# A change to a kernel

A Trainium2 kernel in Tile. Each change is traced through the code before it is run; then its result is given, and at the end why.

## The inputs

From the reference program:

~~~python
D_MODEL = 1024
BATCH = 1
SEQ = 2048
DEPTH = 1
CHUNK = 64
Q_BLOCK = 128
DIFF_HEADS = 4
DIFF_HEAD_DIM = 64
DIFF_V_DIM = 2 * DIFF_HEAD_DIM
DIFF_WIDTH = DIFF_HEADS * DIFF_V_DIM
RET_HEADS = 4
RET_KEY_DIM = 64
RET_V_DIM = 128
RET_WIDTH = RET_HEADS * RET_V_DIM
MIX_WIDTH = DIFF_WIDTH + RET_WIDTH
D_FF = 2816
CONV_WIDTH = 3
EPS = 1e-6
IN_SPLIT = (DIFF_HEADS * 2 * DIFF_HEAD_DIM, DIFF_HEADS * 2 * DIFF_HEAD_DIM, DIFF_WIDTH,
            RET_HEADS * RET_KEY_DIM, RET_HEADS * RET_KEY_DIM, RET_WIDTH, RET_WIDTH)
IN_WIDTH = sum(IN_SPLIT)
kernel_name = "hymba_style_diffattn_retention_convffn"
_first_inputs = setup_inputs
_narrow_inputs = setup_inputs
_drawn_inputs = setup_inputs
def setup_inputs(seed: int = 0) -> dict:
    key = jax.random.key(seed)
    ks = jax.random.split(key, 20)
    nrm = lambda k, shape, s: jax.random.normal(k, shape, jnp.float32) * s
    L = DEPTH
    return {
        "x": nrm(ks[0], (BATCH, SEQ, D_MODEL), 1.0),
        "norm_mix_g": 1.0 + nrm(ks[1], (L, D_MODEL), 0.02),
        "w_in": nrm(ks[2], (L, D_MODEL, IN_WIDTH), D_MODEL ** -0.5),
        "lambda_q1": nrm(ks[3], (L, DIFF_HEAD_DIM), 0.1),
        "lambda_k1": nrm(ks[4], (L, DIFF_HEAD_DIM), 0.1),
        "lambda_q2": nrm(ks[5], (L, DIFF_HEAD_DIM), 0.1),
        "lambda_k2": nrm(ks[6], (L, DIFF_HEAD_DIM), 0.1),
        "diff_subln_g": 1.0 + nrm(ks[7], (L, DIFF_V_DIM), 0.02),
        "ret_gn_g": 1.0 + nrm(ks[8], (L, RET_WIDTH), 0.02),
        "w_out": nrm(ks[9], (L, MIX_WIDTH, D_MODEL), MIX_WIDTH ** -0.5),
        "norm_ffn_g": 1.0 + nrm(ks[10], (L, D_MODEL), 0.02),
        "w_up": nrm(ks[11], (L, D_MODEL, 2 * D_FF), D_MODEL ** -0.5),
        "conv_w": nrm(ks[12], (L, CONV_WIDTH, D_FF), CONV_WIDTH ** -0.5),
        "conv_b": nrm(ks[13], (L, D_FF), 0.02),
        "w_down": nrm(ks[14], (L, D_FF, D_MODEL), D_FF ** -0.5),
        "final_norm_g": 1.0 + nrm(ks[15], (D_MODEL,), 0.02),
    }
def setup_inputs(seed=0):
    import zlib
    import numpy as np
    out = dict(_first_inputs(seed))
    spreads = {}
    factors = {'lambda_q1': 3.863,
     'lambda_k1': 2.802,
     'lambda_q2': 8.0,
     'diff_subln_g': 5.207,
     'ret_gn_g': 7.732,
     'norm_ffn_g': 4.268,
     'conv_b': 6.111,
     'final_norm_g': 2.862}
    for name, (base, spread) in spreads.items():
        noise = np.random.default_rng([zlib.crc32(name.encode()), seed]).standard_normal(out[name].shape)
        drawn = base * np.exp(spread * noise) if base else spread * noise
        out[name] = __import__('jax').numpy.asarray(drawn.astype(out[name].dtype))
    for name, factor in factors.items():
        out[name] = (out[name] * factor).astype(out[name].dtype)
    return out
def setup_inputs(seed=0):
    out = dict(_narrow_inputs(seed))
    wider = {'lambda_q2': 11.7, 'diff_subln_g': 3.31, 'ret_gn_g': 3.36, 'final_norm_g': 3.22}
    for name, times in wider.items():
        mean = out[name].mean()
        out[name] = (mean + times * (out[name] - mean)).astype(out[name].dtype)
    return out
def setup_inputs(seed=0):
    import zlib
    import numpy as np
    out = dict(_drawn_inputs(seed))
    spreads = {}
    factors = {'lambda_q2': 8.0}
    for name, (base, spread) in spreads.items():
        noise = np.random.default_rng([zlib.crc32(name.encode()), seed]).standard_normal(out[name].shape)
        drawn = base * np.exp(spread * noise) if base else spread * noise
        out[name] = __import__('jax').numpy.asarray(drawn.astype(out[name].dtype))
    for name, factor in factors.items():
        out[name] = (out[name] * factor).astype(out[name].dtype)
    return out
~~~

## The kernel

This version passes the check below. Parts that the changes do not touch are left out, as marked.

~~~python
import math
from contextlib import ExitStack
import concourse.bass as bass
import concourse.tile as tile
from concourse import mybir
from concourse.masks import make_identity
from concourse._compat import with_exitstack
F32 = mybir.dt.float32
F32R = mybir.dt.float32r
AF = mybir.ActivationFunctionType
ALU = mybir.AluOpType
PSUM = bass.MemoryType.PSUM
DRAM = bass.MemoryType.DRAM
P = 128
S = 2048
D = 1024
KD = D // P
W = 512
NTG = S // W
DFF = 2816
NC_FF = DFF // P
H = 4
HALF = 1024
EPS = 1e-6
SLOPE = [2.0 ** (-8.0 * (h + 1) / H) for h in range(H)]
LAM_INIT = 0.8 - 0.6 * math.exp(-0.3 * 0)
P0_SHIFT = 11.0 * math.log(2.0)
BIG = 1.0e30
SQ_CLAMP = 2.0 ** 64 - 2.0 ** 40
SQ_SCALE = 2.0 ** -20
SUM_LIMIT = (2.0 ** 128 - 2.0 ** 105) * SQ_SCALE * SQ_SCALE
def f32(ap):
    return ap.bitcast(F32)
@with_exitstack
def block_kernel(ctx: ExitStack, tc: tile.TileContext, x, norm_mix_g, w_in, lq1, lk1, lq2, lk2,
# ... lines 36 to 42 left out
    dram = ctx.enter_context(tc.tile_pool(name="dram", bufs=1, space=DRAM))
    const = ctx.enter_context(tc.tile_pool(name="const", bufs=1))
    small = ctx.enter_context(tc.tile_pool(name="small", bufs=4))
    qk_s = [[dram.tile([2, P, S], F32, name=f"qk_s{t}_{h}") for h in range(H)] for t in range(2)]
    v_s = [dram.tile([2, S, P], F32, name=f"v_s{h}") for h in range(H)]
    rqk_s = [[dram.tile([P, S], F32, name=f"rqk_s{t}_{p}") for p in range(2)] for t in range(2)]
    rv_s = dram.tile([S, W], F32, name="rv_s")
    rg_s = dram.tile([S, W], F32, name="rg_s")
    o_s = [dram.tile([2, P, S], F32, name=f"o_s{h}") for h in range(2 * H)]
    x1_s = [dram.tile([P, D], F32, name=f"x1_s{j}") for j in range(S // P)]
    ident = const.tile([P, P], F32, name="ident")
    make_identity(nc, ident)
    ones = const.tile([P, P], F32, name="ones")
    nc.vector.memset(ones, 1.0)
    sqone = const.tile([P, 1], F32, name="sqone")
    nc.vector.memset(sqone, SQ_SCALE * SQ_SCALE)
    mhalf = const.tile([P, 8], F32, name="mhalf")
    nc.vector.memset(mhalf, -0.5)
    mone = const.tile([P, 1], F32, name="mone")
    nc.vector.memset(mone, -1.0)
    NV = 2 * KD + 4 * NC_FF + 1
    vecs = const.tile([P, NV], F32, name="vecs")
    def turn_vectors(pool, n):
        v_ps = pool.tile([P, W], F32, name="px")
        nc.tensor.transpose(out=v_ps[:, :P], in_=rows, identity=ident)
        nc.vector.tensor_copy(out=vecs[:, n], in_=v_ps[:, n])
    gmix, gffn = vecs[:, 0:KD], vecs[:, KD:2 * KD]
    cb = vecs[:, 2 * KD:2 * KD + NC_FF]
    cw = vecs[:, 2 * KD + NC_FF:2 * KD + 4 * NC_FF].rearrange("p (j c) -> p j c", j=3)
    def rstd_of(ss, n, scale):
        r = small.tile([P, 8], F32, name="rstd", bufs=4)[:, :n]
        nc.gpsimd.tensor_scalar(out=r, in0=ss, scalar1=scale, scalar2=EPS, op0=ALU.mult, op1=ALU.add)
        nc.gpsimd.tensor_tensor(out=r, in0=r, in1=mhalf[:, :n], op=ALU.pow)
        return r
    def norm_tile(xt, pool):
        ss = small.tile([P, 2], F32, name="ss", bufs=8)
        for j in range(2):
            junk = pool.tile([P, W], F32, name="junk", bufs=1)
            nc.scalar.activation(out=junk, in_=xt[:, j * W:(j + 1) * W], func=AF.Square, accum_out=ss[:, j:j + 1])
        nc.gpsimd.tensor_tensor(out=ss[:, 0:1], in0=ss[:, 0:1], in1=ss[:, 1:2], op=ALU.add)
        return rstd_of(ss[:, 0:1], 1, 1.0 / D)
    def transpose_steps(xts, g, hi, lo, psum):
        def step(k):
            ps = psum.tile([P, W], F32, name="px")
            for t in range(4):
                nc.tensor.transpose(out=ps[:, t * P:(t + 1) * P], in_=xts[t][:, k * P:(k + 1) * P], identity=ident)
            nc.scalar.activation(out=hi[:, k, :], in_=ps, func=AF.Identity, scale=g[:, k:k + 1])
            nc.vector.scalar_tensor_tensor(out=lo[:, k, :], in0=ps, scalar=g[:, k:k + 1], in1=f32(hi[:, k, :]),
                                           op0=ALU.mult, op1=ALU.subtract)
        return [(0.44, lambda k=k: step(k)) for k in range(KD)]
    def split(hi, lo, raw, eng=None):
        nc.scalar.copy(out=hi, in_=raw)
        (eng or nc.gpsimd).tensor_tensor(out=lo, in0=raw, in1=f32(hi), op=ALU.subtract)
    def mm3(ps, sh, sl, mh, ml, start, stop):
        nc.tensor.matmul(out=ps, lhsT=sh, rhs=mh, start=start, stop=False)
        nc.tensor.matmul(out=ps, lhsT=sh, rhs=ml, start=False, stop=False)
        nc.tensor.matmul(out=ps, lhsT=sl, rhs=mh, start=False, stop=stop)
    clock = [0.0]
    waiting = []
    class Later:
        def __init__(self, us, fn):
            self.at, self.fn = clock[0] + us, fn
            waiting.append(self)
        def now(self):
            if self.fn is not None:
                fn, self.fn = self.fn, None
                waiting.remove(self)
                fn()
    def issue(step):
        cost, fn = step
        fn()
        clock[0] += cost
        for w in list(waiting):
            if w.at <= clock[0]:
                w.now()
    def settle():
        while waiting:
            waiting[0].now()
    def run(steps):
        for step in steps:
            issue(step)
    def merge(*streams, soon=None, hold=None):
        total = [sum(c for c, _ in st) + 1e-9 for st in streams]
        if soon:
            total = [f * t for f, t in zip(soon, total)]
        done, at_, led = [0.0] * len(streams), [0] * len(streams), []
        while True:
            left_ = [n for n in range(len(streams)) if at_[n] < len(streams[n])]
            if not left_:
                return
            n = min(left_, key=lambda n: (done[n] + 0.5 * streams[n][at_[n]][0]) / total[n])
            traced = nc.cur_bb.bb.instructions
            start = len(traced)
            issue(streams[n][at_[n]])
            if hold is not None:
                pe = [i for i in traced[start:] if i.engine == mybir.EngineType.PE]
                if pe and n == 0:
                    led.append((clock[0], pe[-1]))
                elif pe and n == len(streams) - 1:
                    while len(led) > 1 and led[1][0] <= clock[0] - hold:
                        led.pop(0)
                    if led and led[0][0] <= clock[0] - hold:
                        tc.add_manual_dep(pe[0], led[0][1].name, mybir.DependencyInfo(
                            mybir.DependencyClass.NoSync, mybir.DependencyReason.DATA), reason="issue order")
            done[n] += streams[n][at_[n]][0]
            at_[n] += 1
    def weave(*streams):
        out_ = []
        total = [sum(c for c, _ in st) + 1e-9 for st in streams]
        done, at_ = [0.0] * len(streams), [0] * len(streams)
        while True:
            left_ = [n for n in range(len(streams)) if at_[n] < len(streams[n])]
            if not left_:
                return out_
            n = min(left_, key=lambda n: (done[n] + 0.5 * streams[n][at_[n]][0]) / total[n])
            out_.append(streams[n][at_[n]])
            done[n] += streams[n][at_[n]][0]
            at_[n] += 1
# ... lines 161 to 163 left out
    ps_m = stage_ctx.enter_context(tc.tile_pool(name="ps_m", bufs=2, space=PSUM, side="right"))
    ps_x = left.enter_context(tc.tile_pool(name="ps_x", bufs=2, space=PSUM))
    stage = stage_ctx.enter_context(tc.tile_pool(name="stage", bufs=4, side="right"))
    hA = right.enter_context(tc.tile_pool(name="hA", bufs=1, side="right"))
    wpool = right.enter_context(tc.tile_pool(name="w_in", bufs=9, side="right"))
    CW = 256
    def load_raw(g, q):
        raw = wpool.tile([P, 2, CW], F32, name="raw", bufs=3)
        nc.sync.dma_start(out=raw, in_=w_in[2 * q * P:2 * (q + 1) * P, g * CW:(g + 1) * CW]
                          .rearrange("(k p) c -> p k c", p=P))
        return raw
    def split_w(raws, g, k, eng):
        a = wpool.tile([P, CW], F32R, name="wh")
        b = wpool.tile([P, CW], F32R, name="wl")
        split(a, b, raws[k // 2][:, k % 2, :], eng)
        if k % 2 == 1 and len(raws) < KD // 2:
            raws.append(load_raw(g, len(raws)))
        return a, b
    def norm_load(tg, xp=None):
        xts = []
        for t in range(4):
            xt = (xp or stage).tile([P, D], F32, name="xt" if xp else "st")
            nc.sync.dma_start(out=xt, in_=x[(tg * 4 + t) * P:(tg * 4 + t + 1) * P, :])
            r = norm_tile(xt, stage)
            nc.vector.tensor_scalar(out=xt, in0=xt, scalar1=r, scalar2=None, op0=ALU.mult)
            xts.append(xt)
        return xts
    def norm_steps(tg, pool, hT, psum=None, xp=None):
        steps = []
        def begin():
            xts = norm_load(tg, xp)
            hi = pool.tile([P, KD, W], F32R, name="hh")
            lo = pool.tile([P, KD, W], F32R, name="hl")
            hT[tg] = (hi, lo)
            steps.extend(transpose_steps(xts, gmix, hi, lo, psum or ps_x))
        begin()
        return steps
    def norm_later(tg):
        d = []
        return [(0.01, lambda: d.extend(norm_steps(tg, hA, hT)))] + \
            [(0.44, lambda k=k: d[k][1]()) for k in range(KD)]
    def store_T(g, tg, c, ps):
        ts = slice(tg * W, (tg + 1) * W)
        st = stage.tile([P, D], F32R, name="st")
        if g >= 6:
            nc.scalar.activation(out=f32(st[:, :W]), in_=ps, func=AF.Identity, scale=1.0 if g == 6 else 0.125)
            nc.sync.dma_start(out=rqk_s[g - 6][c][:, ts], in_=f32(st[:, :W]))
        else:
            h = (g % 2) * 2 + c
            sc = -0.125 / SLOPE[h] if g < 2 else 1.0
            nc.scalar.activation(out=st[:, :W], in_=ps, func=AF.Identity, scale=sc)
            def low():
                nc.vector.scalar_tensor_tensor(out=st[:, W:], in0=ps, scalar=sc, in1=f32(st[:, :W]),
                                               op0=ALU.mult, op1=ALU.subtract)
                nc.sync.dma_start(out=qk_s[g // 2][h][:, :, ts].rearrange("l p t -> p l t"),
                                  in_=f32(st).rearrange("p (l t) -> p l t", l=2))
            Later(1.5, low)
    def store_N(g, tt, ps):
        rows = slice(tt * P, (tt + 1) * P)
        st = stage.tile([P, D], F32R, name="st")
        if g < 6:
            nc.scalar.activation(out=st[:, :CW], in_=ps, func=AF.Identity)
            def low():
                nc.vector.tensor_tensor(out=st[:, CW:2 * CW], in0=ps, in1=f32(st[:, :CW]), op=ALU.subtract)
                for j in range(2):
                    nc.sync.dma_start(out=v_s[2 * (g - 4) + j][:, rows, :].rearrange("l t e -> t l e"),
                                      in_=f32(st[:, :2 * CW]).rearrange("p (l h e) -> p l h e", l=2, h=2)[:, :, j, :])
            Later(1.0, low)
        else:
            if g < 10:
                nc.scalar.activation(out=f32(st[:, :CW]), in_=ps, func=AF.Identity)
            else:
                nc.scalar.activation(out=f32(st[:, :CW]), in_=ps, func=AF.Tanh, scale=0.5)
                nc.vector.scalar_tensor_tensor(out=f32(st[:, :CW]), in0=f32(st[:, :CW]), scalar=1.0, in1=ps,
                                               op0=ALU.add, op1=ALU.mult)
            nc.sync.dma_start(out=(rv_s if g < 10 else rg_s)[rows, (g % 2) * CW:(g % 2 + 1) * CW],
                              in_=f32(st[:, :CW]))
    def project_steps(hT, tgs, order, eng, w=None):
        steps = []
        cur = {"w": w, "next": [], "raw": None}
        def unit_steps(n, g, tg, sub, is_first, is_last):
            isT = g in (0, 1, 2, 3, 6, 7)
            def step(k):
                if n == 0 and is_first and k == 0 and cur["w"] is None:
                    raws = [load_raw(g, 0), load_raw(g, 1)]
                    cur["w"] = [split_w(raws, g, kk, eng) for kk in range(KD)]
                if is_first and k == 0 and n + 1 < len(order):
                    cur["raw"] = [load_raw(order[n + 1], 0), load_raw(order[n + 1], 1)]
                hh, hl = hT[tg]
                if k == 0:
                    cur["ps"] = ps_m.tile([P, W], F32, name="pm")
                wh, wl = cur["w"][k]
                if isT:
                    cs = slice(sub * P, (sub + 1) * P)
                    mm3(cur["ps"], wh[:, cs], wl[:, cs], hh[:, k, :], hl[:, k, :], k == 0, k == KD - 1)
                else:
                    hs = slice(sub * P, (sub + 1) * P)
                    mm3(cur["ps"][:, :CW], hh[:, k, hs], hl[:, k, hs], wh, wl, k == 0, k == KD - 1)
                if is_last and n + 1 < len(order):
                    cur["next"].append(split_w(cur["raw"], order[n + 1], k, eng))
                if k == KD - 1:
                    if isT:
                        store_T(g, tg, sub, cur["ps"])
                    else:
                        store_N(g, tg * 4 + sub, cur["ps"][:, :CW])
                    if is_last:
                        cur["w"], cur["next"] = cur["next"], []
            return [(0.65 if isT else 0.33, lambda k=k: step(k)) for k in range(KD)]
        for n, g in enumerate(order):
            units = [(tg, sub) for tg in tgs for sub in range(2 if g in (0, 1, 2, 3, 6, 7) else 4)]
            for u, (tg, sub) in enumerate(units):
                steps += unit_steps(n, g, tg, sub, u == 0, u == len(units) - 1)
        return steps
    tab = left.enter_context(tc.tile_pool(name="tab", bufs=1))
    rt = left.enter_context(tc.tile_pool(name="rt", bufs=1))
    kv = left.enter_context(tc.tile_pool(name="kv", bufs=2))
    hB_ctx = ExitStack()
    hB = hB_ctx.enter_context(tc.tile_pool(name="hB", bufs=1))
    ps_b = hB_ctx.enter_context(tc.tile_pool(name="ps_b", bufs=4, space=PSUM))
    hT = {}
    xn = hB_ctx.enter_context(tc.tile_pool(name="xn", bufs=5))
    scratch = xn.tile([P, D], F32, name="xt")
    rows = scratch[:, :P]
    nc.vector.memset(rows, 0.0)
    nc.scalar.dma_start(out=rows[0:KD, :], in_=norm_mix_g[0].rearrange("(k p) -> k p", p=P))
    steps0 = norm_steps(0, hA, hT, ps_b)
    turn_vectors(ps_b, slice(0, KD))
    raw0 = [load_raw(6, 0), load_raw(6, 1)]
    w0 = [split_w(raw0, 6, k, nc.vector) for k in range(KD)]
    run(steps0)
    B0 = project_steps(hT, [0, 1], [6, 7, 8, 9, 10, 11, 0, 1, 2, 3, 4, 5], nc.vector, w0)
    merge(norm_steps(1, hB, hT, ps_b, xn), B0[:2 * KD])
    B0 = B0[2 * KD:]
    run(B0[:6 * KD])
    B0 = B0[6 * KD:]
    o = KD
    for src, n in ((norm_ffn_g[0], KD), (conv_b[0], NC_FF), (conv_w[0], NC_FF), (conv_w[1], NC_FF),
                   (conv_w[2], NC_FF), (diff_subln_g[0], 1)):
        nc.sync.dma_start(out=rows[o:o + n, :], in_=src.rearrange("(k p) -> k p", p=P))
        o += n
    turn_vectors(ps_b, slice(KD, NV))
    gsub = const.tile([P, 1], F32, name="gsub")
    nc.gpsimd.tensor_scalar(out=gsub, in0=vecs[:, NV - 1:NV], scalar1=1.0 - LAM_INIT, scalar2=0.0,
                            op0=ALU.mult, op1=ALU.add)
    lam4 = scratch[:, P:P + 256].rearrange("p (j c) -> p j c", j=4)
    for j, l in enumerate((lq1, lk1, lq2, lk2)):
        nc.sync.dma_start(out=lam4[:, j, :], in_=l.broadcast_to([P, 64]))
    lprod = scratch[:, 384:512].rearrange("p (j c) -> p j c", j=2)
    lsum = small.tile([P, 2], F32, name="lsum", bufs=1)
    for j in range(2):
        nc.vector.tensor_tensor(out=lprod[:, j, :], in0=lam4[:, 2 * j, :], in1=lam4[:, 2 * j + 1, :], op=ALU.mult)
        nc.vector.tensor_reduce(out=lsum[:, j:j + 1], in_=lprod[:, j, :], axis=mybir.AxisListType.X, op=ALU.add)
    lexp = small.tile([P, 2], F32, name="lexp", bufs=1)
    nc.scalar.activation(out=lexp, in_=lsum, func=AF.Exp)
    neglam = const.tile([P, 1], F32, name="neglam")
    nc.vector.tensor_tensor(out=neglam, in0=lexp[:, 0:1], in1=lexp[:, 1:2], op=ALU.subtract)
    nc.vector.tensor_scalar(out=neglam, in0=neglam, scalar1=LAM_INIT, scalar2=-1.0,
                            op0=ALU.add, op1=ALU.mult)
    OFF = S - P
    dist = tab.tile([P, S], F32, name="dist")
    pin = tc.keep_in_program_order
    nc.gpsimd.iota(dist, pattern=[[1, S]], base=-OFF, channel_multiplier=-1, allow_small_or_imprecise_dtypes=True)
    pin(nc.scalar.activation(out=dist, in_=dist, func=AF.Abs))
    nc.gpsimd.memset(dist[0:64, OFF + 64:OFF + P], BIG)
    lg = [math.log1p(-2.0 ** (-5 - h)) for h in range(4)]
    ikq = xn.tile([P, D], F32, name="xt")[:, :P]
    nc.gpsimd.iota(ikq, pattern=[[1, P]], base=0, channel_multiplier=-1, allow_small_or_imprecise_dtypes=True)
    pin(nc.scalar.activation(out=ikq, in_=ikq, func=AF.Abs))
    irow = xn.tile([P, D], F32, name="xt")[:, :P]
    nc.gpsimd.iota(irow, pattern=[[1, P]], base=1, channel_multiplier=0, allow_small_or_imprecise_dtypes=True)
    icol = tab.tile([P, 1], F32, name="icol")
    nc.gpsimd.iota(icol, pattern=[[0, 1]], base=127, channel_multiplier=-1, allow_small_or_imprecise_dtypes=True)
    dtab = tab.tile([P, 2, 2, P], F32, name="dtab")
    qdec = tab.tile([P, 2, P], F32, name="qdec")
    kdec = tab.tile([P, 2, 2], F32, name="kdec")
# ... lines 339 to 346 left out
    gn = tab.tile([P, 2, 256], F32, name="gn")
    nc.sync.dma_start(out=gn.rearrange("p a b -> p (a b)"), in_=ret_gn_g.broadcast_to([P, W]))
    qbd = [tab.tile([P, 2, 2, P], F32, name=f"qbd{j}") for j in range(2)]
    for j in range(2):
        nc.gpsimd.memset(qbd[j], 0.0)
    gam = tab.tile([P, 2], F32, name="gam")
    state = [tab.tile([P, P], F32, name=f"state{p}") for p in range(2)]
# ... lines 354 to 361 left out
    ps_q = left.enter_context(tc.tile_pool(name="ps_q", bufs=3, space=PSUM))
    ps_o = left.enter_context(tc.tile_pool(name="ps_o", bufs=1, space=PSUM))
    pools = (kv, left.enter_context(tc.tile_pool(name="sp", bufs=5)),
             left.enter_context(tc.tile_pool(name="at", bufs=2)), left.enter_context(tc.tile_pool(name="ob", bufs=1)), 1)
    def retention_steps(units):
        steps = []
        for p, g in units:
            d = {}
            def load(p=p, g=g, d=d):
                rows = slice(g * 256, (g + 1) * 256)
                cs = slice(p * 256, (p + 1) * 256)
                d["qT"] = qT = rt.tile([P, 2, P], F32, name="rqT")
                nc.sync.dma_start(out=qT, in_=rqk_s[0][p][:, rows].rearrange("d (b t) -> d b t", b=2))
                d["kT"] = kT = rt.tile([P, 2, P], F32, name="rkT")
                nc.sync.dma_start(out=kT, in_=rqk_s[1][p][:, rows].rearrange("d (b t) -> d b t", b=2))
                d["v"] = v = rt.tile([P, 2, 256], F32, name="rv")
                nc.sync.dma_start(out=v, in_=rv_s[rows, cs].rearrange("(b t) e -> t b e", b=2))
                d["sg"] = sg = rt.tile([P, 2, 256], F32, name="rg")
                nc.sync.dma_start(out=sg, in_=rg_s[rows, cs].rearrange("(b t) e -> t b e", b=2))
                nc.vector.scalar_tensor_tensor(out=sg, in0=sg, scalar=0.5, in1=gn[:, p:p + 1, :].broadcast_to([P, 2, 256]),
                                               op0=ALU.mult, op1=ALU.mult)
                for j in range(2):
                    js = slice(j * 64, (j + 1) * 64)
                    nc.scalar.copy(out=qbd[0][js, j], in_=qT[js])
                    nc.vector.tensor_tensor(out=qbd[1][js, j], in0=qT[js],
                                            in1=qdec[js, p:p + 1, :].broadcast_to([64, 2, P]), op=ALU.mult)
            def scores(p=p, d=d):
                kT = d["kT"]
                k_ps = ps_x.tile([P, 2, 2, 64], F32, name="px")
                for b in range(2):
                    nc.tensor.transpose(out=k_ps[:, b].rearrange("p j d -> p (j d)"), in_=kT[:, b, :], identity=ident)
                d["kd"] = kd = rt.tile([P, 2, 2, 64], F32, name="rkd")
# ... lines 394 to 396 left out
                d["aT"] = aT = rt.tile([P, 2, 2, P], F32, name="raT")
                s_ps = ps_x.tile([P, 2, 2, P], F32, name="px")
# ... lines 399 to 401 left out
            def block(b, p=p, d=d):
# ... lines 403 to 405 left out
                u_ps = ps_x.tile([P, P], F32, name="px")
# ... lines 407 to 409 left out
                o_ps = ps_x.tile([P, 2, P], F32, name="px")
# ... lines 411 to 416 left out
                if b == 0:
                    d["y"] = rt.tile([P, 2, 2, P], F32, name="ry")
                y = d["y"]
                mv = small.tile([P, 2, 2], F32, name="mv")
                for j in range(2):
                    st6 = small.tile([P, 6], F32, name="st6")
# ... lines 423 to 425 left out
                def norm():
                    for j in range(2):
                        nc.vector.tensor_scalar(out=y[:, b, j, :], in0=o_ps[:, j, :], scalar1=mv[:, j, 0:1],
                                                scalar2=r[:, j:j + 1], op0=ALU.subtract, op1=ALU.mult)
                d["norm"] = Later(3.0, norm)
            def gate(d=d):
                d["norm"].now()
                yf = d["y"].rearrange("p b j e -> p (b j e)")
                nc.vector.tensor_tensor(out=yf, in0=yf, in1=d["sg"].rearrange("p b e -> p (b e)"), op=ALU.mult)
            def store(p=p, g=g, d=d):
                t_ps = ps_x.tile([P, 2, 2, P], F32, name="px")
# ... lines 437 to 439 left out
                stf = stage.tile([P, D], F32R, name="st")
# ... lines 441 to 443 left out
                def low():
                    nc.vector.tensor_tensor(out=st[:, 1], in0=tv, in1=f32(st[:, 0]), op=ALU.subtract)
                    for j in range(2):
                        nc.sync.dma_start(out=o_s[4 + 2 * p + j][:, :, g * 256:(g + 1) * 256].rearrange("l e t -> e l t"),
                                          in_=f32(st[:, :, j, :]))
# ... lines 449 to 453 left out
    def attention_steps(pools, hs, tbs, ahead):
        kv, sp, at, ob, nob = pools
        nk = (tbs[-1] + 1) * W
        heads, pairs = {}, []
        def load_head(h):
            kst = []
            for i in range(2):
                kt = kv.tile([P, S], F32R, name="kst", bufs=3)[:, :nk]
# ... lines 462 to 466 left out
            for c in range(nk // W):
                for l in range(2):
                    t = kv.tile([P, 4, P], F32R, name="v", bufs=8)
# ... lines 470 to 472 left out
        def load_q(d):
            h, b0 = d["h"], d["b0"]
            d["q"] = []
            for i in range(2):
                for l in range(2):
                    qt = kv.tile([P, 256], F32R, name=f"q{i}{l}")
                    for u in range(2):
                        nc.sync.dma_start(out=f32(qt[u * 64:(u + 1) * 64, :]),
                                          in_=qk_s[0][h][l, i * 64:(i + 1) * 64, b0 * P:b0 * P + 256])
                    d["q"].append(qt)
# ... lines 483 to 487 left out
        def score_steps(n, t):
# ... lines 489 to 494 left out
            def step(i, k0):
                grp = d["grp"]
                if i == 0 and k0 == 0:
                    if t == 0 and d["j"] == 0:
                        grp["sum0"] = small.tile([P, 4], F32, name="sum0")
                        grp["ssum"] = small.tile([P, 4], F32, name="ssum")
# ... lines 501 to 504 left out
                if k0 == 0:
                    if nk > HALF:
                        loc[i] = sp.tile([P, S], F32, name="s")
                    elif i == 0:
                        both = sp.tile([P, S], F32, name="s")
# ... lines 510 to 513 left out
                ps = ps_q.tile([P, W], F32, name="pq")
# ... lines 515 to 517 left out
                m2 = small.tile([P, 1], F32, name="m", bufs=8)
# ... lines 519 to 526 left out
                if i == 0:
                    mb = small.tile([P, 1], F32, name="mb")
# ... lines 529 to 532 left out
                sum1 = small.tile([P, 1], F32, name="sum1")
                nc.scalar.activation(out=s[:, :nkt], in_=s[:, :nkt], func=AF.Exp, bias=m2, scale=-1.0, accum_out=sum1)
                rs1 = small.tile([P, 1], F32, name="rs1")
# ... lines 536 to 541 left out
                def differ(c):
                    cs = slice(c * W, min((c + 1) * W, nkt))
                    nc.vector.scalar_tensor_tensor(out=s0[:, cs], in0=s1[:, cs], scalar=rs1, in1=s0[:, cs],
                                                   op0=ALU.mult, op1=ALU.add)
# ... lines 546 to 548 left out
        def value_steps(n):
            d = pairs[n]
            nb = d["b0"] + 2
            loc = {}
            def turn(kp):
                for t in range(2):
                    for later in d["a"][t][1][:kp // 2 + 1]:
                        later.now()
                a_ps = ps_q.tile([P, 2, 2, P], F32, name="pq")
                for u in range(2):
                    for t in range(2):
                        kb = 2 * kp + u
                        nc.tensor.transpose(out=a_ps[:, u, t, :], in_=d["a"][t][0][:, kb * P:(kb + 1) * P], identity=ident)
                ah = at.tile([P, 2, 256], F32R, name="ah")
                al = at.tile([P, 2, 256], F32R, name="al")
                apf = a_ps.rearrange("p u t q -> p u (t q)")
                nc.scalar.copy(out=ah, in_=apf)
                loc[kp] = (ah, al, apf)
            def low(kp):
                ah, al, apf = loc[kp]
                nc.vector.tensor_tensor(out=al, in0=apf, in1=f32(ah), op=ALU.subtract)
            def product(kp):
                if kp == 0:
                    loc["o"] = ps_o.tile([P, 256], F32, name="o_ps")
                vt = heads[d["h"]][1]
                ah, al, _ = loc[kp]
                for u in range(2):
                    kb = 2 * kp + u
                    mm3(loc["o"], vt[0][kb], vt[1][kb], ah[:, u, :], al[:, u, :], kb == 0, kb == nb - 1)
            def close():
                grp = d["grp"]
                if n >= nob and "sums" in pairs[n - nob]:
                    pairs[n - nob]["sums"].now()
                while d["j"] == 0 and len(last_finish) >= nob:
                    last_finish.pop(0).now()
                if d["j"] == 0:
                    grp["oT"] = ob.tile([P, W], F32, name="oT")
                qs = slice(d["j"] * 256, (d["j"] + 1) * 256)
                nc.scalar.copy(out=grp["oT"][:, qs], in_=loc["o"])
                d["sq"] = sq = ob.tile([P, 256], F32, name="sq")
                nc.vector.tensor_scalar(out=sq, in0=loc["o"], scalar1=SQ_CLAMP, scalar2=-SQ_CLAMP,
                                        op0=ALU.min, op1=ALU.max)
                nc.gpsimd.tensor_tensor(out=sq, in0=sq, in1=sq, op=ALU.mult)
                d["sums"] = Later(6.0, lambda: sums(n))
            half_ = nb // 2
            st = []
            lead = LEAD
            for kp in range(min(lead, half_)):
                st += [(0.44, lambda kp=kp: turn(kp)), (0.01, lambda kp=kp: low(kp))]
            for kp in range(half_):
                if kp + lead < half_:
                    st.append((0.44, lambda kp=kp: turn(kp + lead)))
                st.append((0.65, lambda kp=kp: product(kp)))
                if kp + lead < half_:
                    st.append((0.01, lambda kp=kp: low(kp + lead)))
            st.append((0.01, close))
            return st
        def sums(n):
            d = pairs[n]
            ss_ps = ps_x.tile([P, 2], F32, name="px")
            for t in range(2):
                nc.tensor.matmul(out=ss_ps[:, t:t + 1], lhsT=d["sq"][:, t * P:(t + 1) * P], rhs=sqone,
                                 start=True, stop=True)
            nc.vector.tensor_copy(out=d["grp"]["ssum"][:, 2 * d["j"]:2 * d["j"] + 2], in_=ss_ps)
            if d["j"] == 0:
                return
            grp = d["grp"]
            rc = small.tile([P, 4], F32, name="rc")
            nc.vector.reciprocal(out=rc, in_=grp["sum0"])
            tt = small.tile([P, 4], F32, name="tt")
            nc.vector.tensor_tensor(out=tt, in0=grp["ssum"], in1=rc, op=ALU.mult)
            nc.vector.tensor_tensor(out=tt, in0=tt, in1=rc, op=ALU.mult)
            ok = small.tile([P, 4], F32, name="ok")
            nc.gpsimd.tensor_scalar(out=ok, in0=tt, scalar1=SUM_LIMIT, scalar2=None, op0=ALU.is_lt)
            nc.gpsimd.tensor_scalar(out=tt, in0=tt, scalar1=SUM_LIMIT, scalar2=0.0, op0=ALU.min, op1=ALU.max)
            f = rstd_of(tt, 4, 1.0 / (P * SQ_SCALE * SQ_SCALE))
            nc.gpsimd.tensor_tensor(out=rc, in0=rc, in1=ok, op=ALU.mult)
            nc.gpsimd.tensor_tensor(out=f, in0=f, in1=rc, op=ALU.mult)
            grp["dg"] = []
            while last_finish:
                last_finish.pop(0).now()
            for t in range(4):
                dg = ob.tile([P, P], F32, name="dg", bufs=4)
                nc.gpsimd.tensor_scalar(out=dg, in0=ident, scalar1=f[:, t:t + 1], scalar2=0.0,
                                        op0=ALU.mult, op1=ALU.add)
                grp["dg"].append(dg)
            last_finish.append(Later(13.0, lambda: finish(n)))
        def finish(n):
            d = pairs[n]
            grp, h, tb = d["grp"], d["h"], d["tb"]
            b_ps = ps_x.tile([P, W], F32, name="px")
            for t in range(4):
                nc.tensor.matmul(out=b_ps[:, t * P:(t + 1) * P], lhsT=ones, rhs=grp["dg"][t], start=True, stop=True)
            oT = grp["oT"]
            nc.vector.scalar_tensor_tensor(out=oT, in0=b_ps, scalar=gsub, in1=oT, op0=ALU.mult, op1=ALU.mult)
            stf = stage.tile([P, D], F32R, name="st")
            st = stf.rearrange("p (l t) -> p l t", l=2)
            split(st[:, 0, :], st[:, 1, :], oT, nc.vector if tbs[-1] == 3 else None)
            nc.sync.dma_start(out=o_s[h][:, :, tb * W:(tb + 1) * W].rearrange("l e t -> e l t"), in_=f32(st))
        def begin():
            load_head(hs[0])
            load_q(pairs[0])
        N = len(pairs)
        steps = [(0.01, begin)] + score_steps(0, 0) + score_steps(0, 1)
        if N > 1:
            steps += score_steps(1, 0)
        for n in range(N):
            during, after = [], []
            if n + 1 < N:
                during = score_steps(n + 1, 1)
            if n + 2 < N:
                sc = score_steps(n + 2, 0)
                during, after = during + sc[:len(sc) // 2], sc[len(sc) // 2:]
            steps += weave(value_steps(n), during) + after
        return steps
    def out_proj_steps(todo):
        steps = []
        cur = {"w": [], "next": [], "raw": []}
        def load_raw_o(n):
            k = len(cur["raw"])
            raw = wo.tile([P, W], F32, name="wraw", bufs=2)
            nc.sync.dma_start(out=raw, in_=w_out[k * P:(k + 1) * P, n * W:(n + 1) * W])
            cur["raw"].append(raw)
        def split_o(n, k):
            a = wo.tile([P, W], F32R, name="woh", bufs=8)
            b = wo.tile([P, W], F32R, name="wol", bufs=8)
            split(a, b, cur["raw"][k], nc.vector if k % 2 else nc.gpsimd)
            if len(cur["raw"]) < 2 * H:
                load_raw_o(n)
            return a, b
        def load_o(n, tt):
            rows = slice(tt * P, (tt + 1) * P)
            oh = wo.tile([P, 2, 2 * H, P], F32R, name="oh")
            for k in range(2 * H):
                nc.sync.dma_start(out=f32(oh[:, :, k, :]), in_=o_s[k][:, :, rows].rearrange("l e t -> e l t"))
            xt = wo.tile([P, W], F32, name="xt", bufs=XB)
            nc.sync.dma_start(out=xt[:, :W], in_=x[rows, n * W:(n + 1) * W])
            return oh, xt
        def step(u, k):
            n, tt = todo[u]
            change = u + 1 < len(todo) and todo[u + 1][0] != n
            if k == 0:
                if u == 0:
                    for _ in range(2):
                        load_raw_o(n)
                    cur["o"] = load_o(n, tt)
                    cur["w"] = [split_o(n, kk) for kk in range(2 * H)]
                if change:
                    cur["raw"], cur["next"] = [], []
                    for _ in range(2):
                        load_raw_o(todo[u + 1][0])
                cur["ps"] = ps_m.tile([P, W], F32, name="pm")
                if u + 1 < len(todo):
                    cur["on"] = load_o(*todo[u + 1])
            oh, xt = cur["o"]
            wh, wl = cur["w"][k]
            mm3(cur["ps"], oh[:, 0, k, :], oh[:, 1, k, :], wh, wl, k == 0, k == 2 * H - 1)
            if change:
                cur["next"].append(split_o(todo[u + 1][0], k))
            if k == 2 * H - 1:
                nc.vector.tensor_tensor(out=xt[:, :W], in0=cur["ps"], in1=xt[:, :W], op=ALU.add)
                nc.sync.dma_start(out=x1_s[tt][:, n * W:(n + 1) * W], in_=xt[:, :W])
                if u + 1 < len(todo):
                    cur["o"] = cur["on"]
                if change:
                    cur["w"] = cur["next"]
        return [(0.65, lambda u=u, k=k: step(u, k)) for u in range(len(todo)) for k in range(2 * H)]
    DIFF_FIRST = [0, 1, 2, 3, 4, 5, 6, 7, 8, 9, 10, 11]
    SOON, AH1, LEAD = (1.0, 1.0, 1.0), 1, 2
    XB = 2
    H1, H2, H3 = 10.0, None, 5.0
    SOON2, SOON3 = (1.0, 1.0, 1.0), (1.0, 1.0, 1.0)
    merge(attention_steps(pools, range(H), [0, 1], AH1), retention_steps([(p, g) for g in range(4) for p in range(2)]),
          project_steps(hT, [2], DIFF_FIRST, nc.gpsimd) + norm_later(3), soon=SOON, hold=H1)
    merge(attention_steps(pools, range(H), [2], 2), retention_steps([(p, g) for g in range(4, 6) for p in range(2)]),
          project_steps(hT, [3], DIFF_FIRST, nc.gpsimd), soon=SOON2, hold=H2)
    settle()
    right.close()
    wo_ctx = ExitStack()
    wo = wo_ctx.enter_context(tc.tile_pool(name="wo", bufs=2, side="right"))
    outp = out_proj_steps([(0, t) for t in range(12)] + [(1, t) for t in range(16)] + [(0, t) for t in range(12, 16)])
    n_side = 21 * 2 * H
    merge(attention_steps(pools, range(H), [3], 2), retention_steps([(p, g) for g in range(6, 8) for p in range(2)]),
          outp[:n_side], soon=SOON3, hold=H3)
    settle()
    left.close()
    fA = ctx.enter_context(tc.tile_pool(name="fA", bufs=1))
    fw = ctx.enter_context(tc.tile_pool(name="fw", bufs=3))
    ps_t = ctx.enter_context(tc.tile_pool(name="ps_t4", bufs=2, space=PSUM))
    gfin = fA.tile([P, D], F32, name="gfin")
    nc.sync.dma_start(out=gfin, in_=final_norm_g.rearrange("(l d) -> l d", l=1).broadcast_to([P, D]))
    halo = fA.tile([P, NC_FF, 2], F32, name="halo")
    nc.vector.memset(halo, 0.0)
    def h2T_steps(half):
        steps, res = [], []
        for tg in range(2):
            d = {}
            def begin(tg=tg, d=d):
                ys = []
                for t in range(4):
                    y = fA.tile([P, D], F32, name="y", bufs=4)
                    nc.sync.dma_start(out=y, in_=x1_s[half * 8 + 4 * tg + t])
                    r = norm_tile(y, fA)
                    nc.vector.tensor_scalar(out=y, in0=y, scalar1=r, scalar2=None, op0=ALU.mult)
                    ys.append(y)
                hi = fA.tile([P, KD, W], F32R, name="h2h", bufs=2)
                lo = fA.tile([P, KD, W], F32R, name="h2l", bufs=2)
                res.append((hi, lo))
                d["steps"] = transpose_steps(ys, gffn, hi, lo, ps_t)
            steps.append((0.01, begin))
            steps += [(0.44, lambda k=k, d=d: d["steps"][k][1]()) for k in range(KD)]
        return steps, res
    def up_w(half, c, eng=None):
        ws = []
        for part in range(2):
            raw = fw.tile([P, D], F32, name="raw")
            col = part * DFF + c * P
            nc.sync.dma_start(out=raw.rearrange("p (k c) -> p k c", k=KD),
                              in_=w_up[:, col:col + P].rearrange("(k p) c -> p k c", p=P))
            a = fw.tile([P, KD, P], F32R, name="wh")
            b = fw.tile([P, KD, P], F32R, name="wl")
            split(a.rearrange("p k c -> p (k c)"), b.rearrange("p k c -> p (k c)"), raw, eng)
            ws.append((a, b))
        return ws
# ... lines 773 to 778 left out
    fa = ctx.enter_context(tc.tile_pool(name="fa", bufs=2))
    ps_u = ctx.enter_context(tc.tile_pool(name="ps_u", bufs=2, space=PSUM))
    ps_d = ctx.enter_context(tc.tile_pool(name="ps_d", bufs=2, space=PSUM))
    G = 2
    def down_w(c):
        raw = fw.tile([P, D], F32, name="raw")
        nc.sync.dma_start(out=raw, in_=w_down[c * P:(c + 1) * P, :])
        a = fa.tile([P, D], F32R, name="dh")
        b = fa.tile([P, D], F32R, name="dl")
        split(a, b, raw)
        return a, b
    def up_steps(half, c, h2, gs, ds):
        d = {}
        def step(tg, part, k):
            if tg == 0 and part == 0 and k == 0:
                d["ws"] = ahead_w.pop((half, c), None) or up_w(half, c)
                d["g"] = (fa.tile([P, HALF], F32R, name="gh"), fa.tile([P, HALF], F32R, name="gl"))
                gs.append(d["g"])
                d["prev"] = halo[:, c, :]
            if k == 0:
                d[part] = ps_u.tile([P, W], F32, name="pa" if part == 0 else "pb")
# ... lines 800 to 805 left out
            if part == 0:
                pa = d[0]
                asb = fa.tile([P, W + 2], F32, name="asb")
# ... lines 809 to 811 left out
                cv = d["cv"] = fa.tile([P, W], F32, name="cv")
# ... lines 813 to 828 left out
    def down_steps(half, c0, gs, ds, x1):
        last = c0 + G >= NC_FF
        cur = {}
        def step(tt, n, q):
            rows = slice(tt * P, (tt + 1) * P)
            ns = slice(n * W, (n + 1) * W)
            if q == 0:
                cur["ps"] = ps_d.tile([P, W], F32, name="pd")
# ... lines 837 to 840 left out
            nc.vector.tensor_tensor(out=x1[tt][:, ns], in0=cur["ps"], in1=x1[tt][:, ns], op=ALU.add)
# ... lines 842 to 850 left out
    def load_x1(half):
        x1 = []
        for tt in range(8):
            x1.append(fa.tile([P, D], F32, name="x1", bufs=8))
            nc.sync.dma_start(out=x1[tt], in_=x1_s[half * 8 + tt])
        return x1
# ... lines 857 to 880 left out
_INS = ['x', 'norm_mix_g', 'w_in', 'lambda_q1', 'lambda_k1', 'lambda_q2', 'lambda_k2', 'diff_subln_g',
        'ret_gn_g', 'w_out', 'norm_ffn_g', 'w_up', 'conv_w', 'conv_b', 'w_down', 'final_norm_g']
def kernel(**inputs):
# ... lines 884 to 888 left out
    for name in _INS:
        a = _np.ascontiguousarray(inputs[name])
        arrays[f"in_{name}_dram"] = a
        args.append(nc.dram_tensor(f"in_{name}_dram", a.shape, mybir.dt.from_np(a.dtype), kind="ExternalInput").ap())
    args.append(nc.dram_tensor("out_0_dram", (1, S, D), F32, kind="ExternalOutput").ap())
# ... lines 894 to 898 left out
~~~

## The check

Each version is built for the chip and then run in the instruction-level simulator with its race detector on. The run must end, and the outputs must be finite and agree with the reference within bounds. A version can fail by a data race, a semaphore race, a deadlock, NaN or inf, wrong values, a read of memory that it has not written, or a refusal by the build. The simulator fills memory that was never written with NaN and refuses most reads of bytes that still belong to an earlier tile. Tile gives a tile its slot at its first write; tiles of one tag take their slots in the order in which the code first writes them, while other ready work may be reordered; a deadlock over slots is found when the kernel is built. The race detector takes semaphore waits and drains, with what follows from them, as order. Queue order serves between TensorE's matmuls and transposes, except in the row-tile case below; on another engine it does not order a compute instruction's write after an earlier compute instruction's read, whatever the distance. It also counts as data races, when nothing orders them, two engines on one PSUM bank and 32-partition quadrant, reads included; two matmuls from different row tiles of one tiling mode into one bank and quadrant; and two Pool instructions in which different Q7 cores both read or both write the same 16 partitions, the cores being counted from each operand's start partition. A wait on an engine's compute instruction covers its earlier compute instructions. Most reads of SBUF or PSUM bytes last written under another tensor's name are refused, padding included.

## Change 1, to the kernel above

~~~diff
--- before.py
+++ after.py
@@ -179,29 +179,31 @@
         if k % 2 == 1 and len(raws) < KD // 2:
             raws.append(load_raw(g, len(raws)))
         return a, b
-    def norm_load(tg, xp=None):
-        xts = []
+    def norm_load(tg, tiles):
         for t in range(4):
-            xt = (xp or stage).tile([P, D], F32, name="xt" if xp else "st")
-            nc.sync.dma_start(out=xt, in_=x[(tg * 4 + t) * P:(tg * 4 + t + 1) * P, :])
-            r = norm_tile(xt, stage)
-            nc.vector.tensor_scalar(out=xt, in0=xt, scalar1=r, scalar2=None, op0=ALU.mult)
-            xts.append(xt)
-        return xts
-    def norm_steps(tg, pool, hT, psum=None, xp=None):
-        steps = []
-        def begin():
-            xts = norm_load(tg, xp)
-            hi = pool.tile([P, KD, W], F32R, name="hh")
-            lo = pool.tile([P, KD, W], F32R, name="hl")
-            hT[tg] = (hi, lo)
-            steps.extend(transpose_steps(xts, gmix, hi, lo, psum or ps_x))
-        begin()
-        return steps
-    def norm_later(tg):
-        d = []
-        return [(0.01, lambda: d.extend(norm_steps(tg, hA, hT)))] + \
-            [(0.44, lambda k=k: d[k][1]()) for k in range(KD)]
+            nc.sync.dma_start(out=tiles[t], in_=x[(tg * 4 + t) * P:(tg * 4 + t + 1) * P, :])
+            r = norm_tile(tiles[t], stage)
+            nc.vector.tensor_scalar(out=tiles[t], in0=tiles[t], scalar1=r, scalar2=None, op0=ALU.mult)
+        return tiles
+    def norm_steps(tg, pool, hT, psum, xp, name="xt"):
+        xts = norm_load(tg, [xp.tile([P, D], F32, name=name) for t in range(4)])
+        hi = pool.tile([P, KD, W], F32R, name="hh")
+        lo = pool.tile([P, KD, W], F32R, name="hl")
+        hT[tg] = (hi, lo)
+        return transpose_steps(xts, gmix, hi, lo, psum)
+    def norm_later(tg, pool, hT, xp):
+        d = {}
+        def load():
+            both = [xp.tile([P, 2 * D], F32, name="s") for t in range(2)]
+            d["x"] = norm_load(tg, [both[t // 2][:, t % 2 * D:(t % 2 + 1) * D] for t in range(4)])
+        def turn(k):
+            if k == 0:
+                hi = pool.tile([P, KD, W], F32R, name="hh")
+                lo = pool.tile([P, KD, W], F32R, name="hl")
+                hT[tg] = (hi, lo)
+                d["steps"] = transpose_steps(d["x"], gmix, hi, lo, ps_x)
+            d["steps"][k][1]()
+        return [(0.01, load)], [(0.44, lambda k=k: turn(k)) for k in range(KD)]
     def store_T(g, tg, c, ps):
         ts = slice(tg * W, (tg + 1) * W)
         st = stage.tile([P, D], F32R, name="st")
@@ -286,7 +288,7 @@
     rows = scratch[:, :P]
     nc.vector.memset(rows, 0.0)
     nc.scalar.dma_start(out=rows[0:KD, :], in_=norm_mix_g[0].rearrange("(k p) -> k p", p=P))
-    steps0 = norm_steps(0, hA, hT, ps_b)
+    steps0 = norm_steps(0, hA, hT, ps_b, stage, "st")
     turn_vectors(ps_b, slice(0, KD))
     raw0 = [load_raw(6, 0), load_raw(6, 1)]
     w0 = [split_w(raw0, 6, k, nc.vector) for k in range(KD)]
@@ -662,10 +664,11 @@
             steps += weave(value_steps(n), during) + after
         return steps
     def out_proj_steps(todo):
+        ks = [0, 1, 2, 4, 5, 6, 7, 3]
         steps = []
         cur = {"w": [], "next": [], "raw": []}
         def load_raw_o(n):
-            k = len(cur["raw"])
+            k = ks[len(cur["raw"])]
             raw = wo.tile([P, W], F32, name="wraw", bufs=2)
             nc.sync.dma_start(out=raw, in_=w_out[k * P:(k + 1) * P, n * W:(n + 1) * W])
             cur["raw"].append(raw)
@@ -679,7 +682,7 @@
         def load_o(n, tt):
             rows = slice(tt * P, (tt + 1) * P)
             oh = wo.tile([P, 2, 2 * H, P], F32R, name="oh")
-            for k in range(2 * H):
+            for k in ks:
                 nc.sync.dma_start(out=f32(oh[:, :, k, :]), in_=o_s[k][:, :, rows].rearrange("l e t -> e l t"))
             xt = wo.tile([P, W], F32, name="xt", bufs=XB)
             nc.sync.dma_start(out=xt[:, :W], in_=x[rows, n * W:(n + 1) * W])
@@ -702,7 +705,7 @@
                     cur["on"] = load_o(*todo[u + 1])
             oh, xt = cur["o"]
             wh, wl = cur["w"][k]
-            mm3(cur["ps"], oh[:, 0, k, :], oh[:, 1, k, :], wh, wl, k == 0, k == 2 * H - 1)
+            mm3(cur["ps"], oh[:, 0, ks[k], :], oh[:, 1, ks[k], :], wh, wl, k == 0, k == 2 * H - 1)
             if change:
                 cur["next"].append(split_o(todo[u + 1][0], k))
             if k == 2 * H - 1:
@@ -716,10 +719,13 @@
     DIFF_FIRST = [0, 1, 2, 3, 4, 5, 6, 7, 8, 9, 10, 11]
     SOON, AH1, LEAD = (1.0, 1.0, 1.0), 1, 2
     XB = 2
+    XL = 24
     H1, H2, H3 = 10.0, None, 5.0
     SOON2, SOON3 = (1.0, 1.0, 1.0), (1.0, 1.0, 1.0)
+    p2 = project_steps(hT, [2], DIFF_FIRST, nc.gpsimd)
+    n3a, n3b = norm_later(3, hA, hT, pools[1])
     merge(attention_steps(pools, range(H), [0, 1], AH1), retention_steps([(p, g) for g in range(4) for p in range(2)]),
-          project_steps(hT, [2], DIFF_FIRST, nc.gpsimd) + norm_later(3), soon=SOON, hold=H1)
+          p2[:-XL] + n3a + p2[-XL:] + n3b, soon=SOON, hold=H1)
     merge(attention_steps(pools, range(H), [2], 2), retention_steps([(p, g) for g in range(4, 6) for p in range(2)]),
           project_steps(hT, [3], DIFF_FIRST, nc.gpsimd), soon=SOON2, hold=H2)
     settle()
@@ -727,7 +733,7 @@
     wo_ctx = ExitStack()
     wo = wo_ctx.enter_context(tc.tile_pool(name="wo", bufs=2, side="right"))
     outp = out_proj_steps([(0, t) for t in range(12)] + [(1, t) for t in range(16)] + [(0, t) for t in range(12, 16)])
-    n_side = 21 * 2 * H
+    n_side = 24 * 2 * H
     merge(attention_steps(pools, range(H), [3], 2), retention_steps([(p, g) for g in range(6, 8) for p in range(2)]),
           outp[:n_side], soon=SOON3, hold=H3)
     settle()
~~~

### Trace

1. Hunks in order.
 - `norm_load`/`norm_steps`/`norm_later`: input tiles are now passed in. The late norm for `tg=3` takes two `[P, 2*D]` tiles, tag `s`, from `pools[1]` (`sp`, bufs=5). `hh`/`hl` are taken at turn 0, and PSUM stays `ps_x`.
 - `steps0`: pool `stage`, name `st` given explicitly.
 - `out_proj_steps`: contraction order `ks = [0,1,2,4,5,6,7,3]` for the rows of `w_out`, for the loads of `o_s`, and for the slices of `oh`.
 - Merge 1: `norm_later` is split into `n3a`, placed 24 steps before the end of `p2`, and `n3b` at the end.
 - `n_side`: 21 units become 24.

2. Norm refactor for groups 0 and 1. `norm_steps(0, hA, hT, ps_b, stage, "st")` takes four `st` tiles, which fills bufs=4 as before. `norm_steps(1, hB, hT, ps_b, xn)` takes four `xt` tiles beside `scratch`, five in all against bufs=5. The tiles are named before the DMAs, but a slot is bound at the first write, and the DMAs come in the same order. This is equivalent.

3. Shapes in `norm_later`. `both[t // 2][:, t % 2 * D:(t % 2 + 1) * D]` parses as `(t % 2) * D`, giving 0:1024 and 1024:2048 of tiles 0, 0, 1, 1. `2 * D = 2048 = S`, so tag `s` does not grow. Each half is written by its own DMA before `norm_tile` reads it. The pow and add on Pool touch only `small` tiles in SBUF, which is legal.

4. Does `hT[3]` exist before use? `turn(0)` sets it in merge 1, and project steps for `[3]` run in merge 2. hA has bufs=1, so the new `hh` waits for readers of the old one. The old holder in hA is group 0 or one replaced by left-out lines; the last reader in `p2` precedes `n3b` in code. Taking `hh` at turn 0 rather than at load is what keeps `p2[-24:]` reading its own tile.

5. Slots of `s`. In merge 1 `nk` is 1024, so each (pair, t) uses one tile. While `value_steps(n)` runs, (n,0), (n,1), (n+1,0), (n+1,1) and (n+2,0) can live: five of five. Could the two norm tiles starve a score tile while turns of `value_steps(n)` queue behind it in `ps_q` (bufs=3)? The third stream costs about 6·10.4 + 6·10.56 + 3.5 = 129 us, and `n3a` sits about 11.4 us before its end, or 9%. `merge` is proportional, so attention is also in its last 9%. Score costs are left out; with 0.44 a step, attention is about 86 us, leaving 7.6 us. `value_steps(15)` has nb=8, four turns and four products, 4.4 us. The load then lands inside the weave of `value_steps(14)` with `score_steps(15, 1)`, after that score's first step, which `weave` places near its start. Live tiles are then 14's two and 15's two. The second norm tile waits for 14's turns, which need nothing from it. On this estimate there is no cycle, but the left-out costs make it not certain.

6. Does the hold edge close a loop? It ties a PE instruction of stream 2 to a stream-0 PE instruction at least 10 us older on `clock`. Under step 5's placement no attention tile of merge 1 waits on the norm tiles, so no loop closes.

7. `ks` bookkeeping. `load_raw_o` uses `ks[len(cur["raw"])]`, evaluated before the append: lengths 0..7 give rows 0,1,2,4,5,6,7,3. `split_o(n, k)` reads `cur["raw"][k]`, position k, and `cur["w"][k]` is the same position. The product uses `oh[:, 0, ks[k], :]`. At k=3 both sides are row block 4, and at k=7 both are 3. All eight blocks of `oh` are still written. start and stop still test positions 0 and 7. Only the rounding order changes.

8. `n_side = 24 * 8 = 192`. `todo` is (0,0..11) at u=0..11, (1,0..15) at u=12..27, then (0,12..15). The products inside merge 3 are u=0..23, the last being (1,11), whose rows end at 1536. Those rows belong to token groups 0..2, stored and settled before merge 3. The products are in range.

9. What else does a step touch? At `k == 0`: `if u + 1 < len(todo): cur["on"] = load_o(*todo[u + 1])`. Before the change, u=20 was last and prefetched `todo[21] = (1, 9)`, rows 1152:1280, long written. Now u=23 prefetches `todo[24] = (1, 12)`, rows 1536:1664. That is step 184 of 192 in the side stream, inside the merge. It reads `o_s[k][:, :, 1536:1664]` for all eight k, with k=3 last.

10. Who writes `o_s[3][:, :, 1536:2048]`? Only `finish`, with `tb*W = 1536`, for head 3 in merge 3's attention over `[3]`. `finish` is called through `Later(13.0, ...)` made in `sums`, which is called through `Later(6.0, ...)` made in `close`. The last pair's `close` is attention's last step. So the last store is traced at least 19 us of `clock` after attention ends, unless `settle()` forces it first. Step u=23, k=0 lies 8·0.65 = 5.2 us of its own stream before the end of the side stream, while attention is about 96% done. Its last `finish` therefore falls in the `settle()` after `merge`, behind the prefetch.

11. Might something force `finish` earlier? `last_finish.pop(0).now()` runs in `close` and `sums` of later groups only; the last group has none. Head order comes from `hs = range(H)`. The code that builds `pairs` is left out, but whichever head closes last has the same delay. Placing `k=3` last in `load_o` shifts its DMA by a few instructions of the same trace call, not past `settle()`.

12. Could dependency tracking make the read wait for the later write? It follows traced order: the read traced first becomes a read-before-write, and the store waits for it. So the prefetch takes DRAM bytes of `o_s[3]` at columns 1536:1664 that nothing has written. Columns 0:1536 of that tile were written, but these were not. The tile is consumed by u=24 after `settle()` without reloading, because `cur["o"] = cur["on"]`.

13. Ranking. The slot question in step 5 is possible only under unseen costs. The prefetch of (1,12) is certain on every schedule: a read of never-written scratch DRAM. If the DMA were let through, it would carry NaN into the output rows, so NaN is the second reading. The forecast is an unwritten read reported first.

Verdict before the run: it reads memory that it has not written, or goes out of bounds (chance of passing: 5 in 100).

### Result

The version produced NaN or inf.

~~~text
NonfiniteError: o_s3_84 has 32768 nan elements, 100%
~~~

## Trying a fix

Steps 9 to 12 found it: u=23 prefetches (1, 12). The 32768 elements are 2·128·128, one load from `o_s3`, 100% NaN because `finish` has not stored columns 1536:1664. The load must follow `settle()`; deferring it keeps all 24 units.

~~~diff
--- before.py
+++ after.py
@@ -702,5 +702,7 @@
                         load_raw_o(todo[u + 1][0])
                 cur["ps"] = ps_m.tile([P, W], F32, name="pm")
-                if u + 1 < len(todo):
+                if u * 2 * H == n_side:
+                    cur["o"] = load_o(n, tt)
+                if u + 1 < len(todo) and (u + 1) * 2 * H != n_side:
                     cur["on"] = load_o(*todo[u + 1])
             oh, xt = cur["o"]
~~~

Unit 23 loads nothing ahead; unit 24, traced after `settle()`, loads its own tiles and then prefetches unit 25. Tile orders these reads behind the stores. `oh` and `xt` still need two slots each: the reused tiles' readers come earlier. The stale `cur["on"]` is replaced before its product. The build already passed the `s` slots. What remains is a fault in left-out lines that the NaN hid. Chance of passing: 90 in 100.

The patched version passed the check.

The run confirms that the patch cures the fault with `n_side = 24 * 2 * H` kept; it was not run on a chip. The lines that issue `outp[n_side:]` are left out; that unit 24 is traced after `settle()` follows from the printed lines, which issue only `outp[:n_side]` before it. The patch moves more than needed: unit 24's other seven head loads and its `xt` load are traced after `settle()` too. "The load must follow `settle()`" is too strict: the `o_s[3]` part need only follow the `finish` store. Deferring that part alone is another place to mend.

## Why change 1 failed

Tile orders conflicting DRAM accesses as traced, so a store traced after a read of the same bytes waits for it and cannot feed it. The rule comes from step 12, and the check's fill makes never-written bytes NaN. The original `n_side = 21 * 2 * H` was protected because its last prefetch was `(1, 9)`, rows 1152:1280. A chip would be harmed too (not run): unit 24 would use stale DRAM bytes for head 3, and the code settles that.

The trace in hindsight. The cause was right, the reported form was not. Steps 8 to 12 decided it. Step 13's forecast, "an unwritten read reported first", is false: the message is a `NonfiniteError` with NaN, which that step ranked second. Step 3 is loose: `mhalf`, which the pow on Pool also reads, is a `const` tile and not a `small` one, but it lies in SBUF too. Step 5 rested on left-out score costs; a deadlock over slots is found at the build, and the failing version ran as far as its message, so none arose. Step 4 rested partly on left-out lines, and the patched version passed with them as they are. Its last sentence is false: taking `hh` at turn 0 is not what keeps `p2[-24:]` reading its own tile. Those steps read `hT[2]`, and the new tile gets its slot only at its first write, which is in turn 0 even if `tile()` is called at the load.

To carry over. When more units of a prefetching stream are moved beside their producer, check what every moved unit prefetches, the last one's prefetch included, and not only what it computes, against the point where the producer's store is traced.
